# A change to a kernel

A Trainium2 kernel in Tile for eight cores. Each change is traced through the code before it is run; then its result is given, and at the end why.

## The inputs

From the reference program:

~~~python
D_MODEL = 1024
BATCH = 1
SEQ = 1024
DEPTH = 1
CTX_LEN = 256
GRID_W = 64
N_HEADS = 16
N_KV_HEADS = 4
HEAD_DIM = 64
Q_GROUP = N_HEADS // N_KV_HEADS
WINDOW = 128
BLOCK = 128
N_FOURIER_GROUPS = 4
FOURIER_GROUP_DIM = 128
FOURIER_WIDTH = N_FOURIER_GROUPS * FOURIER_GROUP_DIM
D_FF = 2816
ROPE_BASE = 10000.0
AXIS_ROT_DIM = HEAD_DIM // 2
N_MOD = 9
RMS_EPS = 1e-6
NEG_INF = -1e30
ATTN_Q_W = N_HEADS * HEAD_DIM
ATTN_KV_W = N_KV_HEADS * HEAD_DIM
Q_OFF = 0
K_OFF = Q_OFF + ATTN_Q_W
V_OFF = K_OFF + ATTN_KV_W
U_OFF = V_OFF + ATTN_KV_W
GA_OFF = U_OFF + FOURIER_WIDTH
GF_OFF = GA_OFF + D_MODEL
D_IN = GF_OFF + D_MODEL
kernel_name = "hybrid_dit_window_gqa_fnet_macaron"
_drawn_inputs = setup_float32
def setup_float32(seed: int = 0) -> dict:
    key = jax.random.key(0)
    ks = jax.random.split(key, 24)
    f32 = jnp.float32
    def dense(k, shape, fan_in, gain=1.0):
        return jax.random.normal(k, shape, f32) * (gain * fan_in ** -0.5)
    def gain_vec(k, shape):
        return 1.0 + 0.05 * jax.random.normal(k, shape, f32)
    return {
        "x": jax.random.normal(ks[0], (BATCH, SEQ, D_MODEL), f32),
        "c": jax.random.normal(ks[1], (BATCH, D_MODEL), f32),
        "ctx": jax.random.normal(ks[2], (BATCH, CTX_LEN, D_MODEL), f32),
        "c_ctx": jax.random.normal(ks[3], (D_MODEL,), f32),
        "w_ada": dense(ks[4], (DEPTH, D_MODEL, N_MOD * D_MODEL), D_MODEL, 0.5),
        "b_ada": 0.02 * jax.random.normal(ks[5], (DEPTH, N_MOD * D_MODEL), f32),
        "g_ffn1": gain_vec(ks[6], (DEPTH, D_MODEL)),
        "w_ffn1_in": dense(ks[7], (DEPTH, D_MODEL, 2 * D_FF), D_MODEL),
        "w_ffn1_out": dense(ks[8], (DEPTH, D_FF, D_MODEL), D_FF),
        "g_mix": gain_vec(ks[9], (DEPTH, D_MODEL)),
        "w_in": dense(ks[10], (DEPTH, D_MODEL, D_IN), D_MODEL),
        "attn_sink": 0.5 * jax.random.normal(ks[11], (DEPTH, N_HEADS), f32),
        "w_attn_branch": dense(ks[12], (DEPTH, ATTN_Q_W, D_MODEL), ATTN_Q_W),
        "w_fourier_branch": dense(ks[13], (DEPTH, FOURIER_WIDTH, D_MODEL), FOURIER_WIDTH),
        "w_out": dense(ks[14], (DEPTH, D_MODEL, D_MODEL), D_MODEL),
        "g_ffn2": gain_vec(ks[15], (DEPTH, D_MODEL)),
        "w_ffn2_in": dense(ks[16], (DEPTH, D_MODEL, 2 * D_FF), D_MODEL),
        "w_ffn2_out": dense(ks[17], (DEPTH, D_FF, D_MODEL), D_FF),
        "g_final": gain_vec(ks[18], (D_MODEL,)),
    }
def setup_float32(seed=0):
    import zlib
    import numpy as np
    out = dict(_drawn_inputs(seed))
    spreads = {}
    factors = {'ctx': 4.984,
     'b_ada': 3.753,
     'g_ffn1': 7.214,
     'g_mix': 8.0,
     'attn_sink': 8.0,
     'g_ffn2': 7.734}
    for name, (base, spread) in spreads.items():
        noise = np.random.default_rng([zlib.crc32(name.encode()), seed]).standard_normal(out[name].shape)
        drawn = base * np.exp(spread * noise) if base else spread * noise
        out[name] = __import__('jax').numpy.asarray(drawn.astype(out[name].dtype))
    for name, factor in factors.items():
        out[name] = (out[name] * factor).astype(out[name].dtype)
    return out
def setup_inputs():
    return {k: jnp.asarray(v).astype(jnp.bfloat16) for k, v in setup_float32(0).items()}
~~~

## The kernel

This version passes the check below.

~~~python
import numpy as np
import ml_dtypes
import concourse.bass as bass
import concourse.tile as tile
from concourse import mybir
from concourse.libnrt import PhysicalAddress, get_dma_mask_from_physical, logical_to_physical_core_id
F32 = mybir.dt.float32
BF = mybir.dt.bfloat16
ACT = mybir.ActivationFunctionType
ALU = mybir.AluOpType
AX = mybir.AxisListType
EIGHT = ("core_a", "core_b", "hbm")
FOUR = ("core_a", "core_b")
NK = 8
FF = 1408
NFT = 11
SEQ = 1024
LAT = 256
CTX = 64
TOK = LAT + CTX
EPS = 1e-6
LIMIT = 1500000
LNEXP = "natural_log_exp_and_others"
def _phys(arm, logical):
    return PhysicalAddress.from_phys(logical_to_physical_core_id(logical, arm.node_id_4 & 1, trn_type="TRN2"))
def _mask(arm, logical):
    return get_dma_mask_from_physical(arm.pa.phys, _phys(arm, logical).phys)
def _mask_of(arm, src, dst):
    return bin(get_dma_mask_from_physical(_phys(arm, src).phys, _phys(arm, dst).phys)).count("1")
def input_shard_spec():
    return {
        "x": (None, FOUR, None),
        "ctx": (None, FOUR, None),
        "c": (None, EIGHT),
        "c_ctx": (EIGHT,),
        "w_ada": (None, EIGHT, None),
        "w_ffn1_out": (None, "hbm", None),
        "w_ffn2_out": (None, "hbm", None),
        "w_attn_branch": (None, None, "hbm"),
        "w_fourier_branch": (None, None, "hbm"),
        "w_out": (None, "hbm", None),
        "attn_sink": (None, "hbm"),
    }
def _constants():
    b16 = ml_dtypes.bfloat16
    ident = np.eye(128, dtype=np.float32)
    rot = np.zeros((128, 128), np.float32)
    for i in range(64):
        rot[2 * i + 1, 2 * i] = -1.0
        rot[2 * i, 2 * i + 1] = 1.0
    n = np.arange(SEQ)
    inv = 10000.0 ** (-np.arange(0, 32, 2, dtype=np.float64) / 32)
    ang = np.concatenate([(n // 64)[:, None] * inv, (n % 64)[:, None] * inv], axis=1)
    ang = np.repeat(ang.T, 2, axis=0)
    ang = np.concatenate([ang, ang], axis=0)
    cs = np.stack([np.cos(ang), np.sin(ang)], axis=1).astype(np.float32)
    cs = cs.reshape(128, 2, 4, LAT).transpose(2, 0, 1, 3).reshape(4 * 128, 2 * LAT)
    cs = np.repeat(cs.reshape(4, 1, 128, 2 * LAT), 2, axis=1).reshape(8 * 128, 2 * LAT)
    d = np.arange(128)
    fd = 2 * np.pi * np.outer(d, d) / 128
    scale = 1.0 / np.sqrt(128.0 * SEQ)
    dftd = np.concatenate([np.cos(fd), -np.sin(fd)], axis=1) * scale
    fn = 2 * np.pi * (np.outer(n, n) % SEQ) / SEQ
    dn = np.stack([np.cos(fn), np.sin(fn)], axis=0).reshape(2, 8, 128, 4, LAT)
    dn = dn.transpose(3, 2, 1, 0, 4).reshape(4, 1, 128, 8 * 2 * LAT)
    dn = np.repeat(dn, 2, axis=1).reshape(8 * 128, 8 * 2 * LAT)
    q = np.arange(128)[:, None]
    k = np.arange(128)[None, :]
    okl = k >= q
    okr = k <= q
    madd = np.zeros((4, 2, 128, 2, 640), np.float32)
    for j in range(4):
        for b in range(2):
            l = okl if (j, b) != (0, 0) else np.zeros_like(okl)
            r = okr if (j, b) != (3, 1) else np.zeros_like(okr)
            madd[j, :, :, b, 0:128] = np.where(l, 0.0, -1e30)
            madd[j, :, :, b, 256:384] = np.where(r, 0.0, -1e30)
    return {
        "ident": ident.astype(b16),
        "rot": rot.astype(b16),
        "cs": cs,
        "dftd": dftd.astype(b16),
        "dn": dn.astype(b16),
        "madd": madd.reshape(8 * 128, 1280).astype(b16),
    }
def kernel(tc: tile.TileContext, ins: dict, outs: list) -> None:
    nc = tc.nc
    out = outs[0]
    PS = nc.SBUF_PARTITION_STRIDE_BYTES
    C = {k: nc.inline_tensor(v, name="cst_" + k) for k, v in _constants().items()}
    pid = nc.sync.partition_id()
    hpid = pid % 2
    vpid = nc.vector.partition_id()
    vh = vpid % 2
    vj = vpid // 2
    gpid = nc.gpsimd.partition_id()
    w1in, w2in, win = ins["w_ffn1_in"][0], ins["w_ffn2_in"][0], ins["w_in"][0]
    def kp(ap):
        return ap.rearrange("(k p) f -> p k f", p=128)
    with (
        tc.sbuf_pool(name="cst", bufs=1) as cp,
        tc.sbuf_pool(name="wts", bufs=1) as wp,
        tc.sbuf_pool(name="act", bufs=1) as ap_,
        tc.sbuf_pool(name="wrk", bufs=2) as wk,
        tc.psum_pool(name="psb", bufs=2) as pb,
        tc.psum_pool(name="pss", bufs=3) as pq,
        tc.psum_pool(name="pso", bufs=1) as pp_,
        tc.manual_schedule(engines={mybir.EngineType.PE, mybir.EngineType.SP, mybir.EngineType.Activation, mybir.EngineType.DVE}),
    ):
        n_uid = [0]
        def T(pool, shape, dt, name, **kw):
            n_uid[0] += 1
            return pool.tile(shape, dt, name=f"{name}_{n_uid[0]}", tag=kw.pop("tag", name), **kw)
        def sm():
            return T(pq, [128, 512], F32, "sm")
        def smb():
            return T(pq, [128, 512], BF, "smb", tag="sm")
        def big():
            return T(pb, [128, 2, 512], F32, "big")
        SEG = [(0, 128), (128, TOK)]
        r_m1 = T(cp, [128, 8 * 32], F32, "r_m1")
        r_m2 = T(cp, [128, 8 * 112], F32, "r_m2")
        r_y1 = [[T(ap_, [128, 4 * (b - a)], BF, f"r_y1_{a}_{c}") for c in range(2)] for a, b in SEG]
        r_kv = T(ap_, [128, 2560], BF, "r_kv")
        r_u = T(ap_, [128, 2048], BF, "r_u")
        r_f = T(ap_, [128, 512], BF, "r_f")
        r_a = [T(ap_, [128, 512], BF, f"r_a{b}") for b in range(2)]
        r_y2 = [[T(ap_, [128, 512], BF, f"r_y2_{b}_{c}") for c in range(2)] for b in range(2)]
        r_y3 = T(ap_, [128, 1024], BF, "r_y3")
        r_o = [None] + [T(ap_, [128, 1024], BF, f"r_o{r}") for r in range(1, 8)]
        shared = [r_m1, r_m2, *r_y1[0], *r_y1[1], r_kv, r_u, r_f, *r_a, *r_y2[0], *r_y2[1], r_y3, *r_o[1:]]
        xt = T(ap_, [128, 3, 1024], BF, "xt", tag="G1")
        nc.sync.dma_start(xt[:, 0:2, :], ins["x"][0].rearrange("(b p) d -> p b d", p=128))
        cond = T(cp, [128, 2], BF, "cond")
        nc.sync.dma_start(cond[:, 0:1], ins["c"][0].rearrange("(p o) -> p o", o=1))
        nc.sync.dma_start(cond[:, 1:2], ins["c_ctx"][:].rearrange("(p o) -> p o", o=1))
        ident = T(cp, [128, 128], BF, "ident")
        nc.scalar.dma_start(ident[:], C["ident"][:])
        nc.scalar.dma_start(xt[0:64, 2, :], ins["ctx"][0])
        wada_r = ins["w_ada"][0]
        wada = [T(wp, [128, 2304], BF, "wada", bufs=2) for _ in range(4)]
        nc.scalar.dma_start(wada[0][:], wada_r[:, 0:2304])
        rows = T(cp, [128, 128], BF, "rows")
        nc.gpsimd.dma_start(rows[0:72, :], ins["b_ada"][0].rearrange("(r e) -> r e", e=128))
        for i, g in enumerate(("g_ffn1", "g_mix", "g_ffn2")):
            nc.gpsimd.dma_start(rows[72 + 8 * i : 80 + 8 * i, :], ins[g][0].rearrange("(r e) -> r e", e=128))
        GRP = [2, 3, 3, 3]
        inflight, limit = [], [1 << 30]
        def load(dst, src):
            ins_ = nc.sync.dma_start(dst, src).ins
            size = 2 * int(np.prod(dst.shape))
            total = size
            for other, osize in reversed(inflight):
                total += osize
                if total > limit[0]:
                    tc.add_manual_dep(
                        ins_, other.name, mybir.DependencyInfo(mybir.DependencyClass.Sync, mybir.DependencyReason.DATA), reason="loads in flight"
                    )
                    break
            inflight.append((ins_, size))
        def guard(dst, src):
            nc.vector.tensor_copy(dst[0:1], src[0:1])
        def load_in(w, name, tiles, g0, g1):
            for i in range(g0, g1):
                nf, f0 = GRP[i], sum(GRP[:i])
                t = T(wp, [128, NK, 2, nf * 128], BF, f"{name}{i}", tag=f"wfi{i}")
                if i == 1 and name == "w1i":
                    for sd in range(2):
                        guard(t[:, 0, sd, 0:1], mod[:, 0, 0:1])
                for sd in range(2):
                    load(
                        t[:, :, sd, :], kp(w)[:, :, bass.ds(hpid * FF + (sd * 2 * FF + f0 * 128), nf * 128)]
                    )
                tiles.append(t)
        def load_out(w, name):
            v = w.rearrange("(f p) d -> p f d", p=128)
            ta = T(wp, [128, 6, 1024], BF, name + "a", tag="wfoa")
            load(ta[:], v[:, 0:6, :])
            tb = T(wp, [128, 5, 1024], BF, name + "b", tag="wfob")
            load(tb[:], v[:, 6:11, :])
            return [ta[:, f, :] if f < 6 else tb[:, f - 6, :] for f in range(NFT)]
        w1t = []
        load_in(w1in, "w1i", w1t, 0, 1)
        ones = T(cp, [128, 128], BF, "ones")
        nc.vector.memset(ones[:], 1.0)
        mean = T(cp, [128, 128], BF, "mean")
        nc.vector.memset(mean[:], 1.0 / 1024.0)
        epsc = T(cp, [128, 1], F32, "epsc")
        nc.vector.memset(epsc[:], EPS)
        nc.scalar.preload_act_table_set(LNEXP)
        with tc.collective(replica_groups=[list(range(8))], shared_outs=[t[:] for t in shared], sems=24) as cc:
            sem_i = [0]
            def nsem():
                sem_i[0] += 1
                return cc.sems[sem_i[0] - 1]
            POOL = [mybir.EngineType.Pool]
            def send_all(dst, src):
                s = nsem()
                inc = cc.remote_dma_broadcast_einops(
                    dst[:].rearrange("p (r e) -> p r e", r=8), src[:], remote_sem=s, repeat="R p e -> S p R e"
                )
                cc.wait_inc(s, inc, acquire=[dst[:]])
            def send_pair(moves):
                sems = [nsem() for _ in moves]
                for arm in tc.SwitchCoreId(POOL, n=128):
                    pa = arm.pa
                    peer = PhysicalAddress.from_phys(pa.phys ^ 1)
                    for (dst, src), s in zip(moves, sems):
                        cc.remote_dma(dst, src, remote_sem=s, pid=peer.pnc, routing_id=peer.rid, dma_engine_mask=0xFFFF)
                for (dst, src), s in zip(moves, sems):
                    cc.wait_inc(s, 16, acquire=[dst])
            def send_column(dst, src, n):
                s = nsem()
                for arm in tc.SwitchCoreId(POOL, n=256):
                    lg = arm.logical
                    me, first = lg % 8, lg - lg % 8
                    free = 0xFFFF
                    tr = []
                    order = sorted(range(me % 2, 8, 2), key=lambda r: bin(_mask(arm, first + r)).count("1"))
                    for r in order:
                        can = _mask(arm, first + r) & free
                        mine = [e for e in range(16) if can >> e & 1][:4]
                        m = sum(1 << e for e in mine)
                        free &= ~m
                        to = _phys(arm, first + r)
                        tr.append(
                            bass.RemoteDMATransfer(
                                dma_engine_mask=m, srcs=[src], alu_op=bass.HOSTGEN_ALU_COPY,
                                dsts=[bass.Dst(dst[:, (me // 2) * n : (me // 2) * n + n], rid=to.rid, pnc=to.pnc, write_sem=s.sem)],
                            )
                        )
                    cc.remote_dma_fused(tr)
                cc.wait_inc(s, 16, acquire=[dst])
            silf = T(cp, [128, 2], F32, "silf")
            nc.scalar.activation(silf[:], cond[:], ACT.Exp, scale=-1.0)
            silc = T(cp, [128, 4], BF, "silc")
            def silu_cond():
                nc.vector.tensor_scalar(silf[:], silf[:], 1.0, None, ALU.add)
                nc.vector.reciprocal(silf[:], silf[:])
                nc.vector.tensor_tensor(out=silf[:], in0=silf[:], in1=cond[:], op=ALU.mult)
                nc.vector.tensor_copy(silc[:, 0:2], silf[:])
                nc.vector.tensor_tensor(out=silc[:, 2:4], in0=silf[:], in1=silc[:, 0:2], op=ALU.subtract)
            vec = T(cp, [128, 96], F32, "vec")
            mod = T(cp, [128, 72, 2], F32, "mod")
            def ada_mm(mps, t0, a, b):
                for t in range(a, b):
                    w = wada[t // 18]
                    nc.tensor.matmul(mps[:, 4 * (t - t0) : 4 * (t - t0) + 4], w[:, (t % 18) * 128 : (t % 18) * 128 + 128], silc[:], start=True, stop=True)
            def ada_send(mps, t0, t1, recv, nm):
                n = 2 * (t1 - t0)
                ms = T(cp, [128, n], F32, nm)
                nc.vector.tensor_reduce(
                    out=ms[:].rearrange("p (t s) -> p t s", s=2), in_=mps[:, 0 : 2 * n].rearrange("p (t l s) -> p t s l", l=2, s=2), axis=AX.X, op=ALU.add
                )
                send_all(recv, ms)
            def ada_recv(t0, t1, recv):
                nc.vector.tensor_reduce(
                    out=mod[:, t0:t1, :].rearrange("p t s -> p (t s)"), in_=recv[:].rearrange("p (r e) -> p e r", r=8), axis=AX.X, op=ALU.add
                )
                nc.vector.tensor_tensor(
                    out=mod[:, t0:t1, :], in0=mod[:, t0:t1, :], in1=vec[:, t0:t1].unsqueeze(2).broadcast_to([128, t1 - t0, 2]), op=ALU.add
                )
            def gscale(idx, g, nm):
                gs = T(cp, [128, 8, 2], F32, nm)
                nc.vector.scalar_tensor_tensor(
                    out=gs[:], in0=mod[:, 8 * idx : 8 * idx + 8, :], scalar=1.0,
                    in1=vec[:, 72 + 8 * g : 80 + 8 * g].unsqueeze(2).broadcast_to([128, 8, 2]), op0=ALU.add, op1=ALU.mult,
                )
                return gs
            def gate(idx, nm):
                t = T(cp, [128, 8, 2], F32, nm)
                nc.vector.tensor_scalar(t[:], mod[:, 8 * idx : 8 * idx + 8, :], 0.5, None, ALU.mult)
                return t
            hT = T(ap_, [128, NK, TOK], BF, "hT")
            xT = T(ap_, [128, NK, TOK], F32, "xT")
            def rstd(o_, ms):
                nc.scalar.activation(o_, ms, ACT.Ln, bias=epsc[:])
                nc.scalar.activation(o_, o_, ACT.Exp, scale=-0.5)
            def squares(st, xs, d, n):
                m = xs.shape[1]
                sq = T(wk, [128, 1280], BF, "sq")
                sv = sq[:, 0 : m * n].rearrange("p (e n) -> p e n", e=m)
                nc.scalar.activation(sv, xs, ACT.Square)
                for e in range(m):
                    nc.tensor.matmul(st[:, 0:n], mean[:], sv[:, e, :], start=d + e == 0, stop=d + e == NK - 1)
            def apply_norm(st, x, gs, sh, hout, a, b):
                n = b - a
                rs = T(wk, [128, TOK], F32, "rsb", bufs=1)
                rstd(rs[:, 0:n], st[:, 0:n])
                la, lb = min(a, LAT), min(b, LAT)
                for k in range(NK):
                    t = T(wk, [128, TOK], F32, "tn", bufs=4)
                    nc.vector.tensor_tensor(out=t[:, 0:n], in0=x[:, k, a:b], in1=rs[:, 0:n], op=ALU.mult)
                    if k % 3 == 1 and n < TOK:
                        nc.vector.tensor_scalar(hout[:, k, la:lb], t[:, 0 : lb - a], gs[:, k, 0:1], sh[:, k, 0:1], ALU.mult, ALU.add)
                    else:
                        nc.scalar.activation(hout[:, k, la:lb], t[:, 0 : lb - a], ACT.Identity, bias=sh[:, k, 0:1], scale=gs[:, k, 0:1])
                    if b > LAT:
                        nc.gpsimd.tensor_scalar(hout[:, k, LAT:b], t[:, LAT - a : n], gs[:, k, 1:2], sh[:, k, 1:2], ALU.mult, ALU.add)
            st = T(pp_, [128, 512], F32, "po")
            mps = None
            for k in range(NK):
                tr = smb()
                for b in range(3):
                    n = 128 if b < 2 else 64
                    nc.tensor.transpose(tr[:, b * 128 : b * 128 + n], xt[:n, b, k * 128 : k * 128 + 128], ident[:n, :n])
                nc.vector.tensor_copy(xT[:, k, :], tr[:, 0:TOK])
                if k == 1:
                    silu_cond()
                if k % 2:
                    squares(st, xT[:, k - 1 : k + 1, :], k - 1, TOK)
                if k == 5:
                    mps = T(pb, [128, 2, 512], F32, "big")
                    ada_mm(mps[:, 0, :], 0, 0, 16)
                    ada_send(mps[:, 0, :], 0, 16, r_m1, "ms1")
            vps = smb()
            nc.tensor.transpose(vps[:, 0:96], rows[0:96, :], ident[0:96, 0:96])
            nc.vector.tensor_copy(vec[:], vps[:, 0:96])
            ada_recv(0, 16, r_m1)
            gs1 = gscale(1, 0, "gs1")
            load_in(w1in, "w1i", w1t, 1, 3)
            load(wada[1][:], wada_r[:, 2304:4608])
            load_in(w1in, "w1i", w1t, 3, 4)
            apply_norm(st, xT, gs1, mod[:, 0:8, :], hT, 0, TOK)
            def gemm1(wt, h, a, b, put, between):
                n = b - a
                def mm(ps, gi, i, sd, k):
                    nc.tensor.matmul(ps[:, sd, 0:n], wt[gi][:, k, sd, i * 128 : i * 128 + 128], h[:, k, a:b], start=k == 0, stop=k == NK - 1)
                def post(ps, f):
                    sl = T(wk, [128, TOK], F32, "sl", tag="tn", bufs=4)
                    nc.scalar.activation(sl[:, 0:n], ps[:, 0, 0:n], ACT.Silu)
                    nc.vector.tensor_tensor(out=put(f), in0=sl[:, 0:n], in1=ps[:, 1, 0:n], op=ALU.mult)
                def psum(i):
                    return big() if i % 2 or n > 128 else sm()[:, 0:256].rearrange("p (s n) -> p s n", s=2)
                two = [big(), big()]
                for k in range(NK):
                    for i in range(2):
                        for sd in range(2):
                            mm(two[i], 0, i, sd, k)
                for i in range(2):
                    post(two[i], i)
                f = 2
                for gi in range(1, 4):
                    for i in range(GRP[gi]):
                        between(f)
                        ps = psum(f)
                        for sd in range(2):
                            for k in range(NK):
                                mm(ps, gi, i, sd, k)
                        post(ps, f)
                        f += 1
            a1 = T(ap_, [128, NFT, TOK], BF, "a1", tag="G2")
            mp2 = sm()
            late_mod = []
            def rest_of_ada(f):
                if f == 5:
                    ada_mm(mp2, 16, 16, 36)
                if f == 7:
                    ada_mm(mp2, 16, 36, 54)
                if f == 8:
                    ada_mm(mp2, 16, 54, 72)
                    ada_send(mp2, 16, 72, r_m2, "ms2")
                if f == 10:
                    ada_recv(16, 72, r_m2)
                    gt1, gs2, gt2 = gate(2, "gt1"), gscale(4, 1, "gs2"), gate(5, "gt2")
                    gs3, gt3 = gscale(7, 2, "gs3"), gate(8, "gt3")
                    late_mod.extend([gt1, gs2, gt2, gs3, gt3])
            load(wada[2][:], wada_r[:, 4608:6912])
            load(wada[3][:], wada_r[:, 6912:9216])
            limit[0] = LIMIT
            w1o = load_out(ins["w_ffn1_out"][0], "w1o")
            wm = [T(wp, [128, NK, n], BF, f"wm{i}", tag=f"wfi{i}") for i, n in enumerate((512, 768, 768))]
            pieces = [(0, 0, 1536, 256, 256), (0, 256, 1024, 128, 128), (0, 384, 1280, 128, 128)]
            pieces += [(1, 128 * t + 64 * g, 256 * g + 64 * t, 64, 512) for g in range(2) for t in range(4)]
            pieces += [(1, 512, 2048, 256, 512), (2, 0, 2304, 256, 512), (2, 256, 3072, 512, 512)]
            for i, dst, src, n, hs in pieces:
                if i == 1:
                    limit[0] = LIMIT // 2
                load(wm[i][:, :, dst : dst + n], kp(win)[:, :, bass.ds(hpid * hs + src, n)])
            def wcol(k, col, n=128):
                i = 0 if col < 512 else 1 if col < 1280 else 2
                o = col - (0, 512, 1280)[i]
                return wm[i][:, k, o : o + n]
            rot = T(cp, [128, 128], BF, "rot")
            load(rot[:], C["rot"][:])
            cs = T(cp, [128, 2, LAT], F32, "cs")
            load(cs[:], C["cs"][bass.ds(pid * 128, 128), :].rearrange("p (c n) -> p c n", c=2))
            dftd = T(cp, [128, 256], BF, "dftd")
            load(dftd[:], C["dftd"][:])
            madd = T(cp, [128, 2, 640], BF, "madd")
            load(madd[:], C["madd"][bass.ds(pid * 128, 128), :].rearrange("p (b n) -> p b n", b=2))
            sink = T(cp, [128, 8], BF, "sink")
            load(sink[:], ins["attn_sink"][0:1, :].broadcast_to([128, 8]))
            gfin = T(cp, [128, 1024], BF, "gfin")
            load(gfin[:], ins["g_final"][:].rearrange("(o d) -> o d", o=1).broadcast_to([128, 1024]))
            gemm1(w1t, hT, 0, TOK, lambda f: a1[:, f, :], rest_of_ada)
            gt1, gs2, gt2, gs3, gt3 = late_mod
            nc.scalar.preload_act_table_set(LNEXP)
            hM = T(ap_, [128, NK, TOK], BF, "hT")
            def norm_mix(si):
                a, b = SEG[si]
                st = T(pp_, [128, 512], F32, "po")
                for c in range(2):
                    xs = xT[:, 4 * c : 4 * c + 4, a:b]
                    nc.vector.tensor_tensor(out=xs, in0=xs, in1=r_y1[si][c][:].rearrange("p (e n) -> p e n", e=4), op=ALU.add)
                    squares(st, xs, 4 * c, b - a)
                    yield
                apply_norm(st, xT, gs2, mod[:, 24:32, :], hM, a, b)
                yield
            norms = [norm_mix(si) for si in range(2)]
            for si, (a, b) in enumerate(SEG):
                n = b - a
                s1 = [T(ap_, [128, 4, n], BF, f"s1_{si}_{c}") for c in range(2)]
                for c in range(2):
                    for e in range(4):
                        d = 4 * c + e
                        ps = sm()
                        for f in range(NFT):
                            nc.tensor.matmul(ps[:, 0:n], w1o[f][:, d * 128 : d * 128 + 128], a1[:, f, a:b], start=f == 0, stop=f == NFT - 1)
                        if e % 2 == 0:
                            sf = T(wk, [128, 512], F32, "sf", tag="yf")
                            sv = sf[:, 0 : 2 * n].rearrange("p (e n) -> p e n", e=2)
                        for lo, hi, i in [(a, min(b, LAT), 0)] + ([(LAT, b, 1)] if b > LAT else []):
                            nc.scalar.activation(sv[:, e % 2, lo - a : hi - a], ps[:, lo - a : hi - a], ACT.Copy, scale=gt1[:, d, i : i + 1])
                        if e % 2:
                            nc.vector.tensor_copy(s1[c][:, e - 1 : e + 1, :], sv)
                            nc.vector.tensor_tensor(out=xT[:, d - 1 : d + 1, a:b], in0=xT[:, d - 1 : d + 1, a:b], in1=sv, op=ALU.add)
                        if si == 1 and d in (2, 3, 5):
                            next(norms[0])
                    if si == 1 and c == 0:
                        send_pair([(r_y1[1][0][:], s1[0][:].rearrange("p e n -> p (e n)"))])
                if si == 0:
                    send_pair([(r_y1[0][c][:], s1[c][:].rearrange("p e n -> p (e n)")) for c in range(2)])
                else:
                    send_pair([(r_y1[1][1][:], s1[1][:].rearrange("p e n -> p (e n)"))])
            def proj(ps, col, a, b):
                for k in range(NK):
                    nc.tensor.matmul(ps, wcol(k, col), hM[:, k, a:b], start=k == 0, stop=k == NK - 1)
            def rope(ps, m, blk, outs):
                cb = [cs[:, i, 128 * blk : 128 * blk + 128].unsqueeze(1).broadcast_to([128, m, 128]) for i in range(2)]
                v = lambda ap: ap.rearrange("p (t n) -> p t n", n=128)
                raw = T(wk, [128, 512], BF, "raw", bufs=1)
                nc.scalar.copy(raw[:, 0 : 128 * m], ps)
                pr = sm()
                nc.tensor.matmul(pr[:, 0 : 128 * m], rot[:], raw[:, 0 : 128 * m], start=True, stop=True)
                t1 = T(wk, [128, 512], F32, "rt1", bufs=1)
                nc.vector.tensor_tensor(out=v(t1[:, 0 : 128 * m]), in0=v(ps), in1=cb[0], op=ALU.mult)
                t2 = T(wk, [128, 512], F32, "rt2", bufs=1)
                nc.vector.tensor_tensor(out=v(t2[:, 0 : 128 * m]), in0=v(pr[:, 0 : 128 * m]), in1=cb[1], op=ALU.mult)
                nc.vector.tensor_tensor(out=outs, in0=v(t1[:, 0 : 128 * m]), in1=v(t2[:, 0 : 128 * m]), op=ALU.add)
            s_kv = T(ap_, [128, 640], BF, "s_kv", tag="s1_1_0")
            s_u = T(ap_, [128, 2, LAT], BF, "s_u", tag="s1_1_1")
            kloc = T(ap_, [128, 512], BF, "kloc")
            vl = T(ap_, [128, 4, 2, 64], BF, "vl")
            vc = T(ap_, [128, 2, 2, 64], BF, "vc")
            qT = T(ap_, [128, 2, 4, 128], BF, "qT")
            def kv(blk):
                a = 128 * blk
                pv = sm()
                for k in range(NK):
                    nc.tensor.matmul(pv[:, 0:128], hM[:, k, a : a + 128], wcol(k, 384), start=k == 0, stop=k == NK - 1)
                nc.scalar.copy(s_kv[:, 2 * a + 128 : 2 * a + 256], pv[:, 0:128])
                nc.vector.tensor_copy(vl[:, 1 + blk, :, :].rearrange("p g d -> p (g d)"), s_kv[:, 2 * a + 128 : 2 * a + 256])
                pk = sm()
                proj(pk[:, 0 : 128 + CTX * blk], 256, a, a + 128 + CTX * blk)
                if blk:
                    nc.vector.tensor_copy(s_kv[:, 512:576], pk[:, 128:192])
                return pk
            def krope(pk, blk):
                a = 128 * blk
                rope(pk[:, 0:128], 1, blk, kloc[:, 128 + a : 256 + a].unsqueeze(1))
                nc.vector.tensor_copy(s_kv[:, 2 * a : 2 * a + 128], kloc[:, 128 + a : 256 + a])
            def uu(blk):
                a = 128 * blk
                pu = sm()
                for i in range(2):
                    proj(pu[:, 128 * i : 128 * i + 128], 128 * i, a, a + 128)
                nc.scalar.copy(s_u[:, :, a : a + 128], pu[:, 0:256].rearrange("p (e n) -> p e n", e=2))
            def qq(blk):
                pq_ = sm()
                for t in range(4):
                    proj(pq_[:, 128 * t : 128 * t + 128], 512 + 128 * t, 128 * blk, 128 * blk + 128)
                return pq_
            gts = [T(ap_, [128, 4, LAT], BF, f"gates{w}") for w in range(2)]
            def gate_mm(w, blk):
                ps = sm()
                for m in range(4):
                    proj(ps[:, 128 * m : 128 * m + 128], 1024 + 512 * w + 128 * m, 128 * blk, 128 * blk + 128)
                return ps
            pgs = {}
            def gate_part(w, m):
                if m == 0:
                    pgs[w] = sm()
                proj(pgs[w][:, 128 * m : 128 * m + 128], 1024 + 512 * w + 128 * m, 128, 256)
                if m == 3:
                    gate_act(pgs[w], w, 1)
            def gate_act(ps, w, blk):
                nc.scalar.activation(gts[w][:, :, 128 * blk : 128 * blk + 128], ps[:].rearrange("p (m n) -> p m n", m=4), ACT.Tanh, scale=0.5)
            pk = kv(0)
            uu(0)
            krope(pk, 0)
            pqa = qq(0)
            next(norms[1])
            next(norms[1])
            rope(pqa[:], 4, 0, qT[:, 0, :, :])
            next(norms[1])
            pg0 = gate_mm(0, 0)
            gate_act(pg0, 0, 0)
            pg0 = gate_mm(1, 0)
            gate_act(pg0, 1, 0)
            pk = kv(1)
            pc = sm()
            proj(pc[:, 0:CTX], 384, LAT, TOK)
            nc.scalar.copy(s_kv[:, 576:640], pc[:, 0:CTX])
            krope(pk, 1)
            send_column(r_kv[:], s_kv[:], 640)
            uu(1)
            send_column(r_u[:], s_u[:].rearrange("p e n -> p (e n)"), 512)
            pqb = qq(1)
            rope(pqb[:], 4, 1, qT[:, 1, :, :])
            kvs = r_kv[:].rearrange("p (j s) -> p j s", j=4)
            kctx = T(ap_, [128, 4, 64], BF, "kctx")
            vctx = T(ap_, [128, 4, 64], BF, "vctx")
            kcf = kctx[:].rearrange("p j n -> p (j n)")
            vcf = vctx[:].rearrange("p j n -> p (j n)")
            offl = 256 + ((vj + 3) % 4) * 640
            offr = ((vj + 1) % 4) * 640
            nc.vector.tensor_copy(kloc[:, 0:128], r_kv[:, bass.ds(offl, 128)])
            nc.vector.tensor_copy(kctx[:], kvs[:, :, 512:576])
            nc.vector.tensor_copy(kloc[:, 384:512], r_kv[:, bass.ds(offr, 128)])
            nc.vector.tensor_copy(vctx[:], kvs[:, :, 576:640])
            nc.vector.tensor_copy(vl[:, 0, :, :].rearrange("p g d -> p (g d)"), r_kv[:, bass.ds(offl + 128, 128)])
            nc.vector.tensor_copy(vl[:, 3, :, :].rearrange("p g d -> p (g d)"), r_kv[:, bass.ds(offr + 128, 128)])
            def vc_unit():
                for i in range(2):
                    tp = smb()
                    nc.tensor.transpose(tp[:, 0:128], vcf[:, 128 * i : 128 * i + 128], ident[:])
                    nc.vector.tensor_copy(vc[:, i, :, :].rearrange("p g d -> p (g d)"), tp[:, 0:128])
            nsk = T(cp, [128, 8], F32, "nsk")
            nc.vector.tensor_scalar(nsk[:], sink[:], -1.0, None, ALU.mult)
            mn = T(ap_, [128, 16], F32, "mn")
            zs = T(ap_, [128, 16], F32, "zs")
            es = T(ap_, [128, 16], F32, "es")
            aT = [T(ap_, [128, 4, 128], BF, f"aT{b}") for b in range(2)]
            heads = [(b, g, t) for b in range(2) for g in range(2) for t in range(4)]
            col = [8 * b + 2 * t + g for b, g, t in heads]
            jks, pm, pT, po = {}, {}, {}, {}
            def score(i):
                b, g, t = heads[i]
                lo, hi = 64 * g, 64 * g + 64
                ps = big()
                lw = qT[lo:hi, b, t, :]
                nc.tensor.matmul(ps[:, 0, 0:320], lw, kloc[lo:hi, 128 * b : 128 * b + 320], start=True, stop=True)
                nc.tensor.matmul(ps[:, 1, 0:64], lw, kloc[lo:hi, 128 * b + 320 : 128 * b + 384], start=True, stop=True)
                nc.tensor.matmul(ps[:, 1, 64:320], lw, kcf[lo:hi, :], start=True, stop=True)
                jk = T(wk, [128, 2, 320], F32, "jk", tag="sq")
                nc.vector.tensor_tensor_reduce(
                    out=jk[:], in0=ps[:, :, 0:320], in1=madd[:, b, :].rearrange("p (s n) -> p s n", s=2), scale=-0.125,
                    scalar=nsk[:, 4 * g + t : 4 * g + t + 1], op0=ALU.add, op1=ALU.min, accum_out=mn[:, col[i] : col[i] + 1],
                )
                jks[i] = jk
            def expo(i):
                jk = jks[i]
                pm[i] = T(wk, [128, 640], BF, "pm", bufs=3)
                nc.scalar.activation(
                    pm[i][:], jk[:].rearrange("p s n -> p (s n)"), ACT.Exp, bias=mn[:, col[i] : col[i] + 1], scale=-1.0, accum_out=zs[:, col[i] : col[i] + 1]
                )
            def flip(i):
                tp = T(pq, [128, 640], BF, "smt", tag="sm")
                for kb in range(5):
                    nc.tensor.transpose(tp[:, 128 * kb : 128 * kb + 128], pm[i][:, 128 * kb : 128 * kb + 128], ident[:])
                pT[i] = T(wk, [128, 640], BF, "pT", bufs=3)
                (nc.scalar.copy if i % 2 else nc.vector.tensor_copy)(pT[i][:], tp[:])
            def value(i):
                b, g, t = heads[i]
                if i % 8 == 0:
                    po[b] = T(pp_, [128, 512], F32, "po")
                for kb in range(5):
                    vv = vl[:, b + kb, g, :] if kb < 3 else vc[:, kb - 3, g, :]
                    o_ = 128 * t + 64 * g
                    nc.tensor.matmul(po[b][:, o_ : o_ + 64], pT[i][:, 128 * kb : 128 * kb + 128], vv, start=kb == 0, stop=kb == 4)
            osb = {}
            def finish(b):
                c8 = slice(8 * b, 8 * b + 8)
                sv = sink[:].rearrange("p (g t) -> p t g", g=2)
                nc.vector.tensor_tensor(out=es[:, c8].rearrange("p (t g) -> p t g", g=2), in0=mn[:, c8].rearrange("p (t g) -> p t g", g=2), in1=sv, op=ALU.add)
                nc.scalar.activation(es[:, c8], es[:, c8], ACT.Exp)
                nc.vector.tensor_tensor(out=zs[:, c8], in0=zs[:, c8], in1=es[:, c8], op=ALU.add)
                nc.vector.reciprocal(zs[:, c8], zs[:, c8])
                osb[b] = T(wk, [128, 512], BF, "osb", tag="raw", bufs=1)
                nc.vector.tensor_tensor(
                    out=osb[b][:].rearrange("p (c d) -> p c d", d=64), in0=po[b][:].rearrange("p (c d) -> p c d", d=64),
                    in1=zs[:, c8].unsqueeze(2).broadcast_to([128, 8, 64]), op=ALU.mult,
                )
            def turn(b):
                tp = smb()
                for t in range(4):
                    nc.tensor.transpose(tp[:, 128 * t : 128 * t + 128], osb[b][:, 128 * t : 128 * t + 128], ident[:])
                nc.scalar.copy(aT[b][:].rearrange("p t n -> p (t n)"), tp[:])
                send_pair([(r_a[b][:], aT[b][:].rearrange("p t n -> p (t n)"))])
            dn = T(wp, [128, 8, 2, LAT], BF, "dn", tag="wfoa")
            waf = T(wp, [128, 12, 512], BF, "waf", tag="wfi3")
            wat = waf[:, 0:8, :]
            wft = waf[:, 8:12, :]
            wot = T(wp, [128, 4, 1024], BF, "wot", tag="wfob")
            w2t, w2o = [], []
            def late_loads():
                load(dn[:], C["dn"][bass.ds(pid * 128, 128), :].rearrange("p (t c n) -> p t c n", t=8, c=2))
                wa_r = ins["w_attn_branch"][0]
                for o in range(2):
                    for g in range(2):
                        base = (hpid * 512 if o == 0 else (1 - hpid) * 512) + g * 256
                        load(
                            wat[64 * g : 64 * g + 64, 4 * o : 4 * o + 4, :],
                            wa_r[bass.ds(base, 256), :].rearrange("(t d) c -> d t c", d=64),
                        )
                wf_r = ins["w_fourier_branch"][0]
                for o in range(2):
                    base = hpid * 256 if o == 0 else (1 - hpid) * 256
                    load(wft[:, 2 * o : 2 * o + 2, :], wf_r[bass.ds(base, 256), :].rearrange("(t p) c -> p t c", p=128))
                load(wot[:], ins["w_out"][0].rearrange("(t p) c -> p t c", p=128))
                load_in(w2in, "w2i", w2t, 0, 4)
                w2o.extend(load_out(ins["w_ffn2_out"][0], "w2o"))
            us = r_u[:].rearrange("p (j e n) -> p j e n", j=4, e=2)
            z = T(ap_, [128, 8, 2, 256], BF, "z", tag="G1")
            fT = T(ap_, [128, 2, LAT], BF, "fT")
            def four_a(t):
                ps = sm()
                for e in range(2):
                    nc.tensor.matmul(ps[:, 256 * e : 256 * e + 256], us[:, t // 2, e, 128 * (t % 2) : 128 * (t % 2) + 128], dftd[:], start=True, stop=True)
                (nc.scalar.copy if t % 2 else nc.vector.tensor_copy)(z[:, t, :, :].rearrange("p e n -> p (e n)"), ps[:])
            pfb = {}
            def four_b(e, t0, t1):
                if t0 == 0:
                    pfb[e] = sm()
                for t in range(t0, t1):
                    for sd in range(2):
                        nc.tensor.matmul(pfb[e][:, 0:LAT], z[:, t, e, 128 * sd : 128 * sd + 128], dn[:, t, sd, :], start=t + sd == 0, stop=t + sd == 8)
                if t1 == 8:
                    nc.scalar.copy(fT[:, e, :], pfb[e][:, 0:LAT])
                    if e == 1:
                        send_pair([(r_f[:], fT[:].rearrange("p e n -> p (e n)"))])
            yT = T(ap_, [128, 4, LAT], BF, "yT")
            rfv = r_f[:].rearrange("p (e n) -> p e n", e=2)
            rav = [r[:].rearrange("p (t n) -> p t n", t=4) for r in r_a]
            accs = {}
            def merge_part(b, kind, first, last):
                bs = slice(128 * b, 128 * b + 128)
                ps = sm()
                for m in range(4):
                    for i in range(4):
                        if kind == 2:
                            w, rhs = wft, (fT[:, i, bs] if i < 2 else rfv[:, i - 2, bs])
                        else:
                            w, rhs = wat[:, 4 * kind : 4 * kind + 4, :], (rav[b] if kind else aT[b])[:, i, :]
                        nc.tensor.matmul(ps[:, 128 * m : 128 * m + 128], w[:, i, 128 * m : 128 * m + 128], rhs, start=i == 0, stop=i == 3)
                v = lambda ap: ap.rearrange("p (m n) -> p m n", m=4)
                if first:
                    accs[b] = T(wk, [128, 512], F32, "yf")
                    dst = accs[b]
                else:
                    dst = T(wk, [128, 512], F32, "rt1", bufs=1)
                nc.vector.scalar_tensor_tensor(out=v(dst[:]), in0=gts[kind == 2][:, :, bs], scalar=1.0, in1=v(ps[:]), op0=ALU.add, op1=ALU.mult)
                if not first:
                    nc.vector.tensor_tensor(out=yT[:, :, bs] if last else v(accs[b][:]), in0=v(dst[:]), in1=v(accs[b][:]), op=ALU.add)
            x2 = xT
            s2 = [[T(ap_, [128, 4, 128], BF, f"s2_{b}_{c}", tag=f"s1_0_{c}") for c in range(2)] for b in range(2)]
            def wo(b, c):
                bs = slice(128 * b, 128 * b + 128)
                ps = sm()
                for e in range(4):
                    d = 4 * c + e
                    for m in range(4):
                        nc.tensor.matmul(ps[:, 128 * e : 128 * e + 128], wot[:, m, 128 * d : 128 * d + 128], yT[:, m, bs], start=m == 0, stop=m == 3)
                for e in range(4):
                    d = 4 * c + e
                    pe = ps[:, 128 * e : 128 * e + 128]
                    nc.scalar.activation(s2[b][c][:, e, :], pe, ACT.Copy, scale=gt2[:, d, 0:1])
                xs = x2[:, 4 * c : 4 * c + 4, bs]
                nc.vector.tensor_tensor(out=xs, in0=xs, in1=s2[b][c][:], op=ALU.add)
                if c == 1:
                    send_pair([(r_y2[b][i][:], s2[b][i][:].rearrange("p e n -> p (e n)")) for i in range(2)])
            h2 = T(ap_, [128, NK, LAT], BF, "h2", tag="hT")
            def norm_ffn2(b):
                a = 128 * b
                st = sm()
                for c in range(2):
                    xs = x2[:, 4 * c : 4 * c + 4, a : a + 128]
                    nc.vector.tensor_tensor(out=xs, in0=xs, in1=r_y2[b][c][:].rearrange("p (e n) -> p e n", e=4), op=ALU.add)
                    squares(st, xs, 4 * c, 128)
                    yield
                apply_norm(st, x2, gs3, mod[:, 48:56, :], h2, a, a + 128)
                yield
            fill = [lambda: vc_unit()]
            fill += [lambda w=w, m=m: gate_part(w, m) for w in range(2) for m in range(4)]
            fill += [lambda t=t: four_a(t) for t in range(8)]
            fill += [lambda e=e, t=t: four_b(e, t, t + 2) for e in range(2) for t in range(0, 8, 2)]
            nfill = [0]
            def do_fill(n):
                while nfill[0] < min(n, len(fill)):
                    fill[nfill[0]]()
                    nfill[0] += 1
            norms2 = [norm_ffn2(b) for b in range(2)]
            for i in range(19):
                if 0 <= i - 2 < 16:
                    flip(i - 2)
                if i < 16:
                    score(i)
                if 0 <= i - 3 < 16:
                    value(i - 3)
                do_fill(int((i + 1) * 1.7))
                if i < 16:
                    expo(i)
                if i == 4:
                    guard(dn[:, 0, 0, 0:1], r_u[:, 0:1])
                    late_loads()
                if i == 10:
                    finish(0)
                if i == 11:
                    turn(0)
                if i == 14:
                    merge_part(0, 0, True, False)
                if i == 16:
                    merge_part(0, 1, False, False)
            finish(1)
            nc.scalar.preload_act_table_set(LNEXP)
            merge_part(0, 2, False, True)
            turn(1)
            merge_part(1, 2, True, False)
            wo(0, 0)
            wo(0, 1)
            merge_part(1, 0, False, False)
            next(norms2[0])
            next(norms2[0])
            merge_part(1, 1, False, True)
            next(norms2[0])
            nc.scalar.preload_act_table_set("silu_and_others")
            wo(1, 0)
            wo(1, 1)
            a2 = T(ap_, [128, NFT, LAT], BF, "a2", tag="G2")
            offs = [(1 - vh) * 128, vh * 128]
            gemm1(w2t, h2, 0, 128, lambda f: a2[:, f, bass.ds(offs[0], 128)], lambda f: next(norms2[1]) if f in (3, 4, 5) else None)
            x2b = T(ap_, [128, NK, 128], BF, "x2b", tag="yT")
            nc.vector.tensor_copy(x2b[:], x2[:, :, bass.ds(vh * 128, 128)])
            x2r = T(wp, [128, 1024], F32, "x2r", tag="wada", bufs=2)
            gbc = T(wp, [128, 1024], F32, "gbc", tag="wada", bufs=2)
            dg = T(ap_, [128, 8, 128], BF, "dg", tag="gates0")
            nc.vector.tensor_tensor(
                out=dg[:], in0=ident[:].unsqueeze(1).broadcast_to([128, 8, 128]), in1=gt3[:, :, 0:1].broadcast_to([128, 8, 128]), op=ALU.mult
            )
            def own_rows(f):
                if f not in (5, 7):
                    return
                i = f // 6
                tp = smb()
                for k in range(4):
                    nc.tensor.transpose(tp[:, 128 * k : 128 * k + 128], x2b[:, 4 * i + k, :], ident[:])
                nc.scalar.copy(x2r[:, 512 * i : 512 * i + 512], tp[:])
                pg = sm()
                nc.tensor.matmul(pg[:], ones[:], dg[:, 4 * i : 4 * i + 4, :].rearrange("p k n -> p (k n)"), start=True, stop=True)
                nc.scalar.copy(gbc[:, 512 * i : 512 * i + 512], pg[:])
            gemm1(w2t, h2, 128, 256, lambda f: a2[:, f, bass.ds(offs[1], 128)], own_rows)
            nc.scalar.preload_act_table_set(LNEXP)
            s3 = T(wk, [128, 1024], BF, "s3", tag="rt2", bufs=1)
            for i in range(2):
                sl = slice(512 * i, 512 * i + 512)
                ps = sm()
                for f in range(NFT):
                    nc.tensor.matmul(ps[:], a2[:, f, 0:128], w2o[f][:, sl], start=f == 0, stop=f == NFT - 1)
                nc.vector.tensor_tensor(out=s3[:, sl], in0=ps[:], in1=gbc[:, sl], op=ALU.mult)
            send_pair([(r_y3[:], s3[:])])
            nc.gpsimd.tensor_tensor(out=x2r[:], in0=x2r[:], in1=r_y3[:], op=ALU.add)
            x3 = gbc
            cuts = [(0, 512), (512, 768), (768, 1024)]
            s4 = T(ap_, [128, 3], F32, "s4")
            for i, (a, b) in enumerate(cuts):
                sl = slice(a, b)
                ps = sm()
                for f in range(NFT):
                    nc.tensor.matmul(ps[:, 0 : b - a], a2[:, f, 128:256], w2o[f][:, sl], start=f == 0, stop=f == NFT - 1)
                nc.vector.tensor_tensor(out=x3[:, sl], in0=ps[:, 0 : b - a], in1=gbc[:, sl], op=ALU.mult)
                nc.vector.tensor_tensor(out=x3[:, sl], in0=x3[:, sl], in1=x2r[:, sl], op=ALU.add)
                jq = T(wk, [128, 1280], BF, "sq")
                nc.scalar.activation(jq[:, 0 : b - a], x3[:, sl], ACT.Square, accum_out=s4[:, i : i + 1])
                nc.gpsimd.tensor_tensor(out=x3[:, sl], in0=x3[:, sl], in1=gfin[:, sl], op=ALU.mult)
            r4 = T(ap_, [128, 1], F32, "r4")
            nc.vector.tensor_reduce(out=r4[:], in_=s4[:], axis=AX.X, op=ALU.add)
            nc.scalar.activation(r4[:], r4[:], ACT.Ln, bias=epsc[:], scale=1.0 / 1024.0)
            nc.scalar.activation(r4[:], r4[:], ACT.Exp, scale=-0.5)
            o = T(ap_, [128, 1024], BF, "o", tag="qT")
            nc.vector.tensor_scalar(o[:, 0:512], x3[:, 0:512], r4[:], None, ALU.mult)
            nc.scalar.activation(o[:, 512:1024], x3[:, 512:1024], ACT.Copy, scale=r4[:])
            fin = [None] + [nsem() for _ in range(7)]
            for arm in tc.SwitchCoreId(POOL, n=256):
                lg = arm.logical
                me, first = lg % 8, lg - lg % 8
                to = _phys(arm, first)
                if me:
                    cc.remote_dma(r_o[me][:], o[:], remote_sem=fin[me], pid=to.pnc, routing_id=to.rid, dma_engine_mask=_mask(arm, first))
                else:
                    for r in range(1, 8):
                        cc.wait_inc(fin[r], _mask_of(arm, first + r, first), acquire=[r_o[r][:]])
        opid = nc.partition_id()
        with tc.If(opid == 0):
            for r in range(8):
                eng = nc.sync if r % 2 == 0 else nc.scalar
                eng.dma_start(out[0, 128 * r : 128 * r + 128, :], (r_o[r] if r else o)[:])
~~~

## The check

Each version is built for the chip and then run in the instruction-level simulator with its race detector on. The run must end, and the outputs must be finite and agree with the reference within bounds. A version can fail by a data race, a semaphore race, a deadlock, NaN or inf, wrong values, a read of memory that it has not written, or a refusal by the build. The simulator fills memory that was never written with NaN and refuses most reads of bytes that still belong to an earlier tile. Tile gives a tile its slot at its first write; tiles of one tag take their slots in the order in which the code first writes them, while other ready work may be reordered; a deadlock over slots is found when the kernel is built.

## Change 1, to the kernel above

~~~diff
--- before.py
+++ after.py
@@ -276,13 +276,17 @@
             def rstd(o_, ms):
                 nc.scalar.activation(o_, ms, ACT.Ln, bias=epsc[:])
                 nc.scalar.activation(o_, o_, ACT.Exp, scale=-0.5)
-            def squares(st, xs, d, n):
+            def square(xs, n):
                 m = xs.shape[1]
-                sq = T(wk, [128, 1280], BF, "sq")
+                sq = T(wk, [128, 1280], BF, "sq", bufs=3)
                 sv = sq[:, 0 : m * n].rearrange("p (e n) -> p e n", e=m)
                 nc.scalar.activation(sv, xs, ACT.Square)
-                for e in range(m):
+                return sv
+            def add_means(st, sv, d, n):
+                for e in range(sv.shape[1]):
                     nc.tensor.matmul(st[:, 0:n], mean[:], sv[:, e, :], start=d + e == 0, stop=d + e == NK - 1)
+            def squares(st, xs, d, n):
+                add_means(st, square(xs, n), d, n)
             def apply_norm(st, x, gs, sh, hout, a, b):
                 n = b - a
                 rs = T(wk, [128, TOK], F32, "rsb", bufs=1)
@@ -298,23 +302,28 @@
                     if b > LAT:
                         nc.gpsimd.tensor_scalar(hout[:, k, LAT:b], t[:, LAT - a : n], gs[:, k, 1:2], sh[:, k, 1:2], ALU.mult, ALU.add)
             st = T(pp_, [128, 512], F32, "po")
-            mps = None
-            for k in range(NK):
-                tr = smb()
-                for b in range(3):
-                    n = 128 if b < 2 else 64
-                    nc.tensor.transpose(tr[:, b * 128 : b * 128 + n], xt[:n, b, k * 128 : k * 128 + 128], ident[:n, :n])
-                nc.vector.tensor_copy(xT[:, k, :], tr[:, 0:TOK])
-                if k == 1:
+            trs = []
+            for k0, k1 in ((0, 3), (3, 6), (6, 8)):
+                tr = T(pq, [128, 3, TOK], BF, "trx", tag="sm")
+                for k in range(k0, k1):
+                    for b in range(3):
+                        n = 128 if b < 2 else 64
+                        nc.tensor.transpose(tr[:, k - k0, b * 128 : b * 128 + n], xt[:n, b, k * 128 : k * 128 + 128], ident[:n, :n])
+                trs.append((k0, k1, tr))
+            sqs = []
+            for k0, k1, tr in trs:
+                nc.vector.tensor_copy(xT[:, k0:k1, :], tr[:, 0 : k1 - k0, :])
+                sqs.append((k0, square(xT[:, k0:k1, :], TOK)))
+                if k0 == 0:
                     silu_cond()
-                if k % 2:
-                    squares(st, xT[:, k - 1 : k + 1, :], k - 1, TOK)
-                if k == 5:
                     mps = T(pb, [128, 2, 512], F32, "big")
                     ada_mm(mps[:, 0, :], 0, 0, 16)
+                if k0 == 3:
                     ada_send(mps[:, 0, :], 0, 16, r_m1, "ms1")
-            vps = smb()
+            vps = T(pb, [128, 512], BF, "vps", tag="big")
             nc.tensor.transpose(vps[:, 0:96], rows[0:96, :], ident[0:96, 0:96])
+            for k0, sv in sqs:
+                add_means(st, sv, k0, TOK)
             nc.vector.tensor_copy(vec[:], vps[:, 0:96])
             ada_recv(0, 16, r_m1)
             gs1 = gscale(1, 0, "gs1")
@@ -553,7 +562,7 @@
                 nc.tensor.matmul(ps[:, 0, 0:320], lw, kloc[lo:hi, 128 * b : 128 * b + 320], start=True, stop=True)
                 nc.tensor.matmul(ps[:, 1, 0:64], lw, kloc[lo:hi, 128 * b + 320 : 128 * b + 384], start=True, stop=True)
                 nc.tensor.matmul(ps[:, 1, 64:320], lw, kcf[lo:hi, :], start=True, stop=True)
-                jk = T(wk, [128, 2, 320], F32, "jk", tag="sq")
+                jk = T(wk, [128, 2, 320], F32, "jk", tag="sq", bufs=3)
                 nc.vector.tensor_tensor_reduce(
                     out=jk[:], in0=ps[:, :, 0:320], in1=madd[:, b, :].rearrange("p (s n) -> p s n", s=2), scale=-0.125,
                     scalar=nsk[:, 4 * g + t : 4 * g + t + 1], op0=ALU.add, op1=ALU.min, accum_out=mn[:, col[i] : col[i] + 1],
@@ -780,7 +789,7 @@
                     nc.tensor.matmul(ps[:, 0 : b - a], a2[:, f, 128:256], w2o[f][:, sl], start=f == 0, stop=f == NFT - 1)
                 nc.vector.tensor_tensor(out=x3[:, sl], in0=ps[:, 0 : b - a], in1=gbc[:, sl], op=ALU.mult)
                 nc.vector.tensor_tensor(out=x3[:, sl], in0=x3[:, sl], in1=x2r[:, sl], op=ALU.add)
-                jq = T(wk, [128, 1280], BF, "sq")
+                jq = T(wk, [128, 1280], BF, "sq", bufs=3)
                 nc.scalar.activation(jq[:, 0 : b - a], x3[:, sl], ACT.Square, accum_out=s4[:, i : i + 1])
                 nc.gpsimd.tensor_tensor(out=x3[:, sl], in0=x3[:, sl], in1=gfin[:, sl], op=ALU.mult)
             r4 = T(ap_, [128, 1], F32, "r4")
~~~

### Trace

1. Hunks in order. (a) `squares` splits into `square` (ACT Square into tag "sq", now `bufs=3`) and `add_means` (PE matmuls into `st`). (b) The prologue transposes go into three `trx` tiles [128,3,320] bf16, tag "sm"; the copies become three wide ones; `ada_mm`, `ada_send` and `silu_cond` move; `vps` moves from "sm" to "big" in `pb`; the mean matmuls move behind the `vps` transpose. (c) `jk` gets `bufs=3`. (d) `jq` gets `bufs=3`. No semaphore allocation changes.

2. Tag consistency: does any user of "sq" keep the pool default of 2? The users are `square`, `jk` and `jq`, and each carries `bufs=3`. `squares`, called by `norm_mix` and `norm_ffn2`, goes through `square`. They agree.

3. SBUF space: "sq" slots are 1280 × 2 = 2560 B, and `jk` is 2 × 320 × 4 = 2560 B, so growth is 2560 B per partition. With small tiles rounded up to 32 B:
 - cst: r_m1 1024, r_m2 3584, ident/rows/ones/mean 1024, cond/epsc/silf/silc 128, vec 384, mod 576, ms1 128, ms2 448, six gate and scale tiles 384, rot 256, cs 2048, dftd 512, madd 2560, sink 32, gfin 2048, nsk 32: 15168.
 - wts: wada 2 × 4608 = 9216, wfi0 8192, wfi1 to wfi3 36864, wfoa 12288, wfob 10240: 76800.
 - act, received tiles: r_y1 5120, r_kv 5120, r_u 4096, r_f 1024, r_a 2048, r_y2 4096, r_y3 2048, r_o 14336: 37888.
 - act, the rest: G1 8192, hT 5120, xT 10240, G2 7040, s1_0 2048, s1_1 3072, kloc 1024, vl 1024, vc 512, qT 2048, gates 4096, kctx/vctx 1024, mn/zs/es 192, aT 2048, fT 1024, yT 2048, s4/r4 64: 50816. The act pool is 88704.
 - wrk: sq 7680, rsb 1280, tn 5120, yf 4096, raw 1024, rt1 2048, rt2 2048, pm 3840, pT 3840: 30976.
 The total is 15168 + 76800 + 88704 + 30976 = 211648 B. The Trainium skill's SBUF page gives 224 KiB active less 16 KiB descriptor scratch, about 208 KiB. It fits with about 1,200 B left.

4. PSUM shape: `trx` is 3 × 320 × 2 = 1920 B, under the 2 KiB bank that one "sm" slot takes. `vps` at 1024 B sits in a 4096 B "big" slot. The pools still total 2 × 2 + 3 + 1 = 8 banks. The last element of `tr[:, 2, 256:320]` ends at byte 1920, so no transpose crosses a bank.

5. Transpose values: outputs start at (k−k0) × 640 + b × 256 bytes, multiples of 4, with even lengths 128, 128, 64. The PSUM page of the Trainium skill says a 2-byte transpose writes pairs as 4-byte words and lands properly for aligned even runs. It also never accumulates, so bits cleared by neighbouring transposes in that bank cost nothing.
 Group (0,3) fills [0:3, 0:320]. Group (6,8) fills only rows 0 and 1; does the copy read row 2? `tr[:, 0 : k1 - k0, :]` reads 0:2, so the unwritten row is never touched.

6. Copies and squares: `xT[:, 0:3, :]`, `3:6`, `6:8` cover all eight planes. The copy reads bf16 PSUM and writes fp32 SBUF, legal on VectorE. `sv` is m × n = 960, 960, 640 of 1280 elements, viewed as [128, m, 320], the shape of `xs`. Each `sv` is written whole by one Square before `add_means` reads it through the tile dependency.

7. Accumulation in `st`: trips are d = 0 with e 0..2, d = 3 with e 0..2, d = 6 with e 0..1, so d + e runs 0..7. Start falls only at 0 and stop only at 7. `st` owns the "po" bank and no other group uses it meanwhile. `rstd` reads `st` after the eighth matmul through its tile dependency.

8. Could the order deadlock over slots? PE: nine transposes into slot 0 of "sm", nine into slot 1, six into slot 2, all free at the start; then `ada_mm`, `vps`, and the eight mean matmuls. DVE: copy 0, `silu_cond`, copy 1, the `ada_send` reduction, copy 2, the `vec` copy, `ada_recv`. ACT: `silf` Exp, then three Squares.
 - `ada_mm` needs `silc`, from DVE after copy 0, which needs only the first transposes.
 - The reduction needs `ada_mm`, which PE issues before anything that needs copy 2.
 - Copy 2 follows the reduction; Square 2 follows copy 2; the last means follow Square 2. PE has already passed `ada_mm` and `vps`. There is no cycle.
 - Three squares are live before any mean matmul, and three "sq" slots exist. With two, the third Square would wait for means printed later; three leaves no such wait.

9. Slots after the prologue: `mps` and `vps` take both "big" slots. `gemm1` then opens `two = [big(), big()]`; the first needs the `ada_send` reduction done, the second the `vec` copy done, and both come earlier on DVE than `gemm1`'s own inputs. For n = 320 `psum` always returns `big()`, so "sm" is needed next by `mp2` at f = 5, long after copy 0 reads the first `trx`.

10. `mps` is now first assigned inside the loop: k0 = 0 binds it, k0 = 3 uses it in `ada_send`. The removed `mps = None` is not needed. `ada_mm` follows `silu_cond()` in program order, so `silc` is written before its first read. `xt` and `ident` are still read only after their DMAs.

11. Could two engines meet in one PSUM bank? DVE reads `trx` 0 while PE writes `trx` 1 or 2, in separate banks. The reduction reads `mps` while PE writes `vps` in the other "big" slot, and `st` has its own bank. Within a tile, Tile orders writer and reader.

12. Attention with three `jk` slots: `score(i)` writes one, `expo(i)` reads it; at i = 0, 8 and 15 the slot reused was read three scores back. Reuse waits only on an `expo` issued earlier. `jq` has three cuts and slots already released. The scores and the exchange are unchanged.

13. Weighing: the riskiest new access is the third Square held before any mean matmul, and `bufs=3` on every "sq" user closes it. The remaining doubt is the space sum, which clears the limit by about 1,200 B. The sums add the same terms in the same order, so values should agree. The forecast is a pass.

Verdict before the run: it passes the check (chance of passing: 87 in 100).

### Result

The version passed the check.

## Why change 1 passed

A near version read memory that it had not written, or went out of bounds:

~~~text
concourse.bass_interp.WorkerFailure: Worker process crashed during simulation: 1 (exit code 1), 2 (exit code 1), 3 (exit code 1), 4 (exit code 1), 5 (exit code 1), 6 (exit code 1), 7 (exit code 1), 8 (exit code 1)
Worker 1 raised RuntimeError: Attempt to read data for sbuf tensor silc_37_179 (id: 42) accessed memory that's uninitialized
(The other workers' errors are in this exception's `raised`, and on stderr.)
~~~

From that version to this one:

~~~diff
--- before.py
+++ after.py
@@ -311,15 +311,18 @@
                         nc.tensor.transpose(tr[:, k - k0, b * 128 : b * 128 + n], xt[:n, b, k * 128 : k * 128 + 128], ident[:n, :n])
                 trs.append((k0, k1, tr))
-            mps = T(pb, [128, 2, 512], F32, "big")
-            ada_mm(mps[:, 0, :], 0, 0, 16)
+            sqs = []
+            for k0, k1, tr in trs:
+                nc.vector.tensor_copy(xT[:, k0:k1, :], tr[:, 0 : k1 - k0, :])
+                sqs.append((k0, square(xT[:, k0:k1, :], TOK)))
+                if k0 == 0:
+                    silu_cond()
+                    mps = T(pb, [128, 2, 512], F32, "big")
+                    ada_mm(mps[:, 0, :], 0, 0, 16)
+                if k0 == 3:
+                    ada_send(mps[:, 0, :], 0, 16, r_m1, "ms1")
             vps = T(pb, [128, 512], BF, "vps", tag="big")
             nc.tensor.transpose(vps[:, 0:96], rows[0:96, :], ident[0:96, 0:96])
-            for k0, k1, tr in trs:
-                nc.vector.tensor_copy(xT[:, k0:k1, :], tr[:, 0 : k1 - k0, :])
-                add_means(st, square(xT[:, k0:k1, :], TOK), k0, TOK)
-                if k0 == 0:
-                    silu_cond()
-                if k0 == 3:
-                    ada_send(mps[:, 0, :], 0, 16, r_m1, "ms1")
+            for k0, sv in sqs:
+                add_means(st, sv, k0, TOK)
             nc.vector.tensor_copy(vec[:], vps[:, 0:96])
             ada_recv(0, 16, r_m1)
~~~

The place most easily broken is the first read of `silc`. Its bytes are written only inside `silu_cond()`, by `nc.vector.tensor_copy(silc[:, 0:2], silf[:])` and the subtract into `silc[:, 2:4]`. In this version `silu_cond()` runs in the `k0 == 0` branch two lines above `ada_mm(mps[:, 0, :], 0, 0, 16)`, so the matmuls that take `silc[:]` as operand are traced after those writes and depend on them.

The near version called `ada_mm` before the loop that contains `silu_cond()`. The simulator stopped on it: "sbuf tensor silc_37_179 ... accessed memory that's uninitialized". Tile draws dependencies from the order in which the code is traced, so a read traced before the only writer has nothing to wait for.

The second delicate place is holding three squares before any mean matmul. On PE, `ada_mm`, the `vps` transpose and then all of `add_means` come in that order, and `bufs=3` on each user of tag "sq" gives every `sv` its own slot. `start=d + e == 0` and `stop=d + e == NK - 1` still mark the first and last of eight matmuls into `st`.

On a chip. No chip run of this version is shown, and a pass in the simulator leaves that open.

The trace in hindsight. The forecast was right. Step 10 decided it: "`ada_mm` follows `silu_cond()` in program order, so `silc` is written before its first read". The near run confirms that this order carries the result, though step 13 named the third Square as the riskiest access instead.

Step 8 is incomplete, not false, in "`ada_mm` needs `silc`, from DVE after copy 0, which needs only the first transposes": `silu_cond` also needs `silf`, written by the ACT Exp, and `cond`, loaded by DMA. Both are issued earlier, so its conclusion of no cycle stands. Step 12 is false for the first three scores: at i = 0, 1 and 2 no score lies three back, and the "sq" slots they reuse were last held by squares of `norm_mix`, so that reuse waits on their mean matmuls and not on an `expo`. Those matmuls are issued earlier, so its conclusion is unharmed.

The pass settles that the build found room, the doubt left by step 3, and that no slot cycle exists, as step 8 held.

To carry over. When a prologue is reordered so that matmuls move ahead of other work, find the helper that writes each operand, here `silu_cond()` for `silc`, and check that its call is traced above the first read.
